# A change to a kernel

A Trainium2 kernel in raw Bass. Each change is traced through the code before it is run; then its result is given, and at the end why.

## The inputs

From the reference program:

~~~python
D_MODEL = 1024
BATCH = 1
SEQ = 512
DEPTH = 1
N_MEM = 256
RMS_EPS = 1e-6
GN_EPS = 1e-5
ATT_HEADS = 8
ATT_HEAD_DIM = 64
ATT_WIDTH = ATT_HEADS * ATT_HEAD_DIM
ROT_DIM = ATT_HEAD_DIM // 4
ROPE_THETA = 500000.0
DILATED_PATTERNS = ((128, 1), (512, 4), (2048, 16))
RET_HEADS = 4
RET_HEAD_DIM = 128
RET_WIDTH = RET_HEADS * RET_HEAD_DIM
RET_CHUNK = 128
RET_ROPE_THETA = 10000.0
MIX_WIDTH = ATT_WIDTH + RET_WIDTH
IN_PROJ_WIDTH = 3 * ATT_WIDTH + 4 * RET_WIDTH
XATT_HEADS = 4
XATT_HEAD_DIM = D_MODEL // XATT_HEADS
FFN_HIDDEN = -(-(8 * D_MODEL) // (3 * 256)) * 256
DEPTH_2 = 2
HEAD_DIM = 64
LRU_WIDTH = D_MODEL // 2
LRU_BLOCKS = LRU_WIDTH // HEAD_DIM
SB_HEADS = D_MODEL // 256
FOX_HEADS = D_MODEL // 256
SB_WIDTH = SB_HEADS * HEAD_DIM
FOX_WIDTH = FOX_HEADS * HEAD_DIM
D_MIX = LRU_WIDTH + SB_WIDTH + FOX_WIDTH
CONV_WIDTH = 4
LRU_C = 8.0
D_FF = 2816
Q_BLOCK = 128
N_SUB = 3
EPS = 1e-6
N_IN = sum(SPLIT_SIZES)
_drawn_inputs = setup_inputs
def setup_inputs(seed=0):
    out = dict(first_inputs(seed))
    for name, value in second_inputs(seed + 1).items():
        if name != "x":
            out[name + "_2"] = value
    return out
def setup_inputs(seed=0):
    import zlib
    import numpy as np
    out = dict(_drawn_inputs(seed))
    spreads = {}
    factors = {'b_ada_2': 2.966,
     'b_fgate_2': 47.184,
     'conv_b_2': 5.288,
     'b_rgate_2': 63.413,
     'b_igate_2': 24.999,
     'g_qk_2': 5.613}
    for name, (base, spread) in spreads.items():
        noise = np.random.default_rng([zlib.crc32(name.encode()), seed]).standard_normal(out[name].shape)
        drawn = base * np.exp(spread * noise) if base else spread * noise
        out[name] = __import__('jax').numpy.asarray(drawn.astype(out[name].dtype))
    for name, factor in factors.items():
        out[name] = (out[name] * factor).astype(out[name].dtype)
    return out
~~~

## The kernel

This version passes the check below. Parts that the changes do not touch are left out, as marked.

~~~python
from collections import deque
from contextlib import ExitStack
import numpy as np
import concourse.bass as bass
from concourse import mybir
F32 = mybir.dt.float32
F32R = mybir.dt.float32r
ALU = mybir.AluOpType
ACT = mybir.ActivationFunctionType
AX = mybir.AxisListType
D = 1024
S = 512
KT = 8
TT = 4
NMEM = 256
FF = 2816
HALF = 11
# ... lines 18 to 20 left out
C_ID, C_TRI, C_NT, C_NONE, C_SADD, C_CADD, C_SMUL, C_PA, C_PR, C_SEL, C_ONE = (
    0, 128, 640, 768, 896, 1024, 1152, 1280, 1408, 1536, 1538)
CB_W = 1540
# ... lines 24 to 50 left out
    for at, dim, theta, width in ((0, 16, 500000.0, 64), (2, 128, 10000.0, 128)):
# ... lines 52 to 95 left out
class Queues:
# ... lines 97 to 100 left out
        self.done = {}
# ... lines 102 to 120 left out
    def put(self, engine, op, after, sem, by, args, kw):
# ... lines 122 to 129 left out
        if sem is not None:
            self.count[sem] = self.count.get(sem, 0) + by
        self.todo[engine].append((op, args, kw, flat, sem, by))
# ... lines 133 to 135 left out
        if sem is not None:
            self.done[(sem, self.count[sem])] = self.clock[unit] + (2.0 if unit == "dma" else 0.0)
        return (sem, self.count[sem]) if sem is not None else None
    def pe(self, op, after, *args, mark=False, **kw):
        return self.put("pe", op, after, "pe" if mark else None, 1, args, kw)
    def act(self, op, after, *args, **kw):
        return self.put("act", op, after, "act", 1, args, kw)
    def table(self, name):
        self.put("act", op_preload, (), None, 0, (name,), {})
    def dve(self, op, after, *args, **kw):
        return self.put("dve", op, after, "dve", 1, args, kw)
    def pool(self, op, after, *args, **kw):
        return self.put("pool", op, after, "pool", 1, args, kw)
    def dma(self, sem, op, after, *args, engine="sp", **kw):
        return self.put(engine, op, after, sem, 16, args, kw)
# ... lines 151 to 156 left out
    def last(self, *engines):
        return [(e, self.count[e]) for e in engines if self.count.get(e)]
    def run(self, name, engine, sems):
        seen = {}
        for op, args, kw, after, sem, by in self.todo[name]:
# ... lines 162 to 164 left out
            for s in sorted(need):
                if seen.get(s, 0) < need[s]:
                    engine.wait_ge(sems[s], need[s])
                    seen[s] = need[s]
            ins = op(engine, *args, **kw)
            if sem is not None:
                ins.then_inc(sems[sem], by)
def build(nc, I, out):
    Q = Queues()
    base = (nc.sbuf_base + 127) // 128 * 128
    TB = 2048
    def at(name, off_bytes, shape, dt=F32):
        return nc.alloc_sbuf_tensor_at(name, shape, dt, offset=base + off_bytes)
    X = at("X", 0, [128, KT, S])
    HH = at("HH", 8 * TB, [128, KT, S], F32R)
    HL = at("HL", 16 * TB, [128, KT, S], F32R)
    NS, NW, SLAB = 3, 3, 2048
    WS = at("WS", 24 * TB, [128, NS, SLAB])
    WH = at("WH", 36 * TB, [128, NW, SLAB], F32R)
    WL = at("WL", 48 * TB, [128, NW, SLAB], F32R)
    coff = [60 * TB]
    def const(name, shape, dt=F32):
# ... lines 187 to 190 left out
    CB = const("CB", [128, CB_W])
    ACC = const("ACC", [128, 512])
    PC = const("PC", [128, 340])
# ... lines 194 to 196 left out
    NSM = 6
    SD = const("SD", [128, NSM, 16])
    RC = const("RC", [128, NSM, 16])
    CC = const("CC", [128, 8])
    CS = const("CS", [128, 8])
    EPS = const("EPS", [128, 4])
    SM = const("SM", [128, 4, 4])
    LAM = const("LAM", [128, 4, 4])
    FG = const("FG", [128, 6, 16])
    BF = const("BF", [128, 4])
    R0 = 66
    def region(name, t, shape, dt=F32):
# ... lines 209 to 211 left out
    SQ = region("SQ", 33, [128, 2, S])
    TM = region("TM", 35, [128, 2, S])
    XTM = region("XTM", 0, [128, TT, D])
    PR = region("PR", 20, [128, 5, 128])
    AQ = region("AQ", 0, [128, 4, S])
    AK = region("AK", 4, [128, 4, S])
    RG = region("RG", 4, [128, 4, S])
    AV = region("AV", 8, [128, TT, 512])
    RQ = region("RQ", 12, [128, 4, S])
# ... lines 221 to 226 left out
    MH = region("MH", 0, [128, KT, NMEM], F32R)
    ML = region("ML", 4, [128, KT, NMEM], F32R)
# ... lines 229 to 235 left out
    GH = region("GH", 0, [128, HALF, S], F32R)
    GL = region("GL", 11, [128, HALF, S], F32R)
    Y1 = region("Y1", 22, [128, KT, S])
    SG = region("SG", 30, [128, 2, S])
    FXQ = region("FXQ", 0, [128, 2, S])
    FXK = region("FXK", 2, [128, 2, S])
    FXV = region("FXV", 4, [128, TT, 256])
    SBQ = region("SBQ", 6, [128, 2, S])
    SBK = region("SBK", 8, [128, 2, S])
    SBV = region("SBV", 10, [128, TT, 256])
    LA = region("LA", 12, [128, 4, S])
    LB = region("LB", 16, [128, 4, S])
    LC = region("LC", 20, [128, 4, S])
    FB = region("FB", 24, [128, 4, S])
    LD = region("LD", 6, [128, 4, S])
# ... lines 251 to 260 left out
    PB = [nc.alloc_psum_tensor(f"PB{i}", [128, 512], F32) for i in range(8)]
    free = {b: None for b in range(8)}
    ring = deque([0, 1, 2, 3])
    held = set()
    def take(hold=False):
        b = next(x for x in ring if x not in held)
        ring.remove(b)
        ring.append(b)
        if hold:
            held.add(b)
        return b
    def let_go(b, tok):
        free[b] = tok
        held.discard(b)
    ident = CB[:, C_ID:C_ID + 128]
    def f(ap):
        return ap.bitcast(F32)
    def mm(out_, l, r, start, stop, *after, mark=False, skip=False):
        return Q.pe(op_matmul, (*after,), out_, l, r, start=start, stop=stop, skip_group_check=skip, mark=mark)
# ... lines 280 to 287 left out
    class Task:
        def __init__(self, gen):
            self.gen, self.need, self.over, self.steps = gen, None, False, 0
        def at(self):
            return asks(self.need)
        def step(self):
            try:
                self.need = next(self.gen)
                self.steps += 1
            except StopIteration:
                self.over = True
    class Window:
        def __init__(self, gens, width, gate=None):
# ... lines 301 to 312 left out
        def step(self):
            best = min(self.options(), key=lambda x: x[0])
            t = best[1]
            if t is None:
                t = Task(self.rest.popleft())
                self.live.append(t)
                self.begun += 1
            t.step()
            if t.over:
                self.live.remove(t)
            self.over = not self.rest and not self.live
    chains = {}
    def chain(name, work):
        chains.setdefault(name, deque()).append(work if isinstance(work, Window) else Task(work))
    def best():
        for c in chains.values():
            while c and c[0].over:
                c.popleft()
        live = [(c[0].at(), n) for n, c in chains.items() if c]
        return min(live) if live else (None, None)
    def pump(most=3):
        for _ in range(most):
# ... lines 335 to 341 left out
    def drain(*names):
        while True:
            at_, name = best()
            if name is None or (names and not any(chains.get(n) for n in names)):
                return
            assert at_ < BLOCKED
            chains[name][0].step()
    def run(gen):
        for _ in gen:
            pump()
    def force(known):
        while not known():
            at_, name = best()
            assert name is not None and at_ < BLOCKED
            chains[name][0].step()
    items = []
    def w_cols(w, c0, n, kt=KT):
# ... lines 359 to 422 left out
    def emit_dma():
# ... lines 424 to 427 left out
        kind, src, dims = order[i]
        s = i % NS
        if kind == "ada":
            dst = WS[:, s, :].rearrange("p (k n) -> p k n", k=4)
        elif kind == "w2":
            dst = WS[:, s, 0:2048].rearrange("p (k t c) -> p k t c", k=KT, t=2)
        else:
            dst = WS[:, s, 0:dims[0] * dims[1]].rearrange("p (k c) -> p k c", k=dims[0])
# ... lines 436 to 443 left out
    def flush_ada():
        while pend:
            l, n, tok = pend.pop(0)
# ... lines 447 to 451 left out
            bias = PC[:, 196 + 72 * l + 4 * n:196 + 72 * l + 4 * n + 4]
# ... lines 453 to 455 left out
        yield [x[2] for x in pend]
        flush_ada()
    def emit_use():
        i = pos["use"]
        pos["use"] += 1
        kind, src, dims = order[i]
# ... lines 462 to 477 left out
        else:
# ... lines 479 to 482 left out
            hi = Q.act(op_activation, (ws_in[s], wh_free[h],), WH[:, h, 0:n], WS[:, s, 0:n], ACT.Copy)
            lo = Q.dve(op_tensor_tensor, (ws_in[s], hi, wh_free[h],), WL[:, h, 0:n], WS[:, s, 0:n], f(WH[:, h, 0:n]), ALU.subtract)
# ... lines 485 to 490 left out
    def next_slab():
# ... lines 492 to 497 left out
        kind, _, dims = weights[i]
# ... lines 499 to 511 left out
        mm(out_, wh, xl, False, False, skip=skip)
        return mm(out_, wl, xh, False, stop, mark=mark, skip=skip)
# ... lines 514 to 516 left out
        return mm(out_, xl, wh, False, stop, mark=mark)
    def proj_fm(ntile, xh, xl, xt, evac, kouter, ntok=S, m0=0, unit=2, ks=tuple(range(KT))):
# ... lines 519 to 522 left out
        for c, (k, m) in enumerate(seq):
            first, last = k == ks[0], k == ks[-1]
# ... lines 525 to 533 left out
    def proj_tm(ntok, xh, xl, xt, evac):
        i, vh, vl, wt = next_slab()
        for b2 in range(ntok // 2):
            b = take(True)
            for u in range(2):
                j = 2 * b2 + u
                for k in range(KT):
                    t = mm3_x(PB[b][:, u * 256:(u + 1) * 256], xh[:, k, j * 128:(j + 1) * 128],
                              xl[:, k, j * 128:(j + 1) * 128], vh[:, k, :], vl[:, k, :],
                              k == 0, k == KT - 1, wt, xt[k], free[b] if k == 0 and u == 0 else None,
                              mark=(k == KT - 1))
                    if k % 4 == 3:
                        yield
# ... lines 547 to 552 stand in the diff
                   first and j == 0, last and j == ntok - 1, tok, cb_in,
                   free[b] if first and j == 0 else None, mark=(j == ntok - 1), skip=True)
        return t
# ... lines 556 to 565 stand in the diff
        for j in range(ntok):
            for g in range(ng):
                c = j * ng + g
# ... lines 569 to 574 stand in the diff
    sq_free = [None, None]
# ... lines 576 to 581 stand in the diff
        sqn[0] += 1
        t = Q.act(op_activation, (tok, sq_free[i],), SQ[:, i, :], src, ACT.Square)
        return i, t
    def watch(tile, toks, sqs, least=1):
        for m in range(KT):
            if len(toks) <= max(m, least - 1):
                yield lambda m=m: len(toks) > max(m, least - 1)
                yield toks[m]
            i = min(m, 1)
            sq = Q.act(op_activation, (toks[m], sq_free[i]), SQ[:, i, :], tile(m), ACT.Square)
            if 0 < m < KT - 1:
                total = sq_free[1] = Q.pool(op_tensor_tensor, (sq, total), SQ[:, 0, :], SQ[:, 0, :], SQ[:, 1, :],
                                            ALU.add)
            else:
                total = sq
            if m == KT - 2:
                yield total
                add_stat(0, total, 6, True, False)
        yield sq
        sqs.append(add_stat(1, sq, 6, False, True))
    def add_stat(i, t, b, first, last):
        u = stat(SQ[:, i, :], b, one, 1, first, t, last=last)
        sq_free[i] = u
        return u
# ... lines 606 to 619 stand in the diff
            if s_col is None:
                hi = Q.act(op_activation, (ts[k], h_free), HH[:, k, :], TM[:, i, :], ACT.Copy)
            else:
                hi = Q.act(op_activation, (ts[k], h_free, par), HH[:, k, :], TM[:, i, :], ACT.Identity, bias=s_col(k))
            if k + 1 < KT:
                scaled(k + 1)
            if s_col is None:
                lo = Q.dve(op_tensor_tensor, (ts[k], hi), HL[:, k, :], TM[:, i, :], f(HH[:, k, :]), ALU.subtract)
            else:
                lo = Q.dve(op_scalar_tensor_tensor, (ts[k], hi), out=HL[:, k, :], in0=TM[:, i, :], scalar=s_col(k),
                           in1=f(HH[:, k, :]), op0=ALU.add, op1=ALU.subtract)
            h_tok_[k] = h_tok[k] = [hi, lo]
            yield
    def rms_x():
# ... lines 634 to 636 left out
        a = Q.act(op_activation, (u, eps_tok), SD[:, s, 0:TT], SD[:, s, 12:16], ACT.Sqrt, bias=EPS[:, 0:1],
                  scale=1.0 / D)
        r = Q.dve(op_reciprocal, (a,), RC[:, s, 0:TT], SD[:, s, 0:TT])
        rt = spread(5, s, 1, r)
        yield from make_h(gcol("pre_mix_g"), None, 5, rt, pc_tok)
    def rms_h(tok, a_col, s_col, par, sb=6, rb=5):
        s, r = root(sb, TT, 1.0 / D, 0, tok)
        yield r
        rt = spread(rb, s, 1, r)
        yield from make_h(a_col, s_col, rb, rt, par)
    def split_into(k, src, tok):
        hi = Q.act(op_activation, (tok,), HH[:, k, :], src, ACT.Copy)
        lo = Q.dve(op_tensor_tensor, (tok, hi,), HL[:, k, :], src, f(HH[:, k, :]), ALU.subtract)
        h_tok[k] = [hi, lo]
    x_in = [Q.dma(f"x{j}", op_dma_start, (), XTM[:, j, :], I["x"][0, j * 128:(j + 1) * 128, :])
            for j in range(2)]
    cb_in = Q.dma("cb", op_dma_start, (), CB[:, :], I["c_b"], engine="act")
    cc_in = Q.dma("cc", op_dma_start, (), CC[:, :], I["c_2"].rearrange("o (p k) -> p (o k)", k=8), engine="act")
    x_in += [Q.dma(f"x{j}", op_dma_start, (), XTM[:, j, :], I["x"][0, j * 128:(j + 1) * 128, :])
             for j in range(2, 4)]
    z_tok = Q.pool(op_memset, (), PR[:, :, :], 0.0)
# ... lines 658 to 664 stand in the diff
        rows(0, at_row, I[name][0].rearrange("(a b) -> a b", b=128))
        gains[name] = at_row
        at_row += 8
    for name in ("attn_gn_g", "ret_gn_g"):
        rows(0, at_row, I[name][0].rearrange("(a b) -> a b", b=128))
# ... lines 670 to 675 stand in the diff
            nonlocal at_row
            rows(1 + l, at_row, v)
            P2[(name, l)] = 64 + 66 * l + at_row
            at_row += n
        add("g_norm", I["g_norm_2"][l].rearrange("j (a b) -> (j a) b", b=128), 24)
        add("conv_w", I["conv_w_2"][l].rearrange("j (a b) -> (j a) b", b=128), 16)
        for nm in ("conv_b_2", "b_rgate_2", "b_igate_2", "lru_lambda_2"):
# ... lines 683 to 689 stand in the diff
    msk_in = Q.dma("ct", op_dma_start, (), MSK[:, :], I["c_t"][:, T_MASK:T_MASK + 512], engine="act")
    rope_in = Q.dma("ct", op_dma_start, (), ROPE[:, :, :], I["c_t"][:, T_ROPE:T_DEC].rearrange("p (a b) -> p a b", a=4), engine="act")
    for _ in range(NS):
        emit_dma()
    e0 = Q.dve(op_memset, (), EPS[:, 0:1], RMS_EPS)
    e0 = Q.dve(op_memset, (), EPS[:, 1:2], GN_EPS)
    eps_tok = Q.dve(op_memset, (), EPS[:, 2:3], 1.0)
    cs_tok = Q.act(op_activation, (cc_in,), CS[:, :], CC[:, :], ACT.Silu)
    for j in range(TT):
        for hf in range(2):
            t = Q.act(op_activation, (x_in[j], sq_free[hf]), SQ[:, hf, :], XTM[:, j, hf * 512:(hf + 1) * 512],
                      ACT.Square, accum_out=SD[:, 0, 4 + 2 * j + hf:5 + 2 * j + hf])
            sq_free[hf] = t
    st = t
    for m in range(KT):
        b = take()
        for j in range(TT):
            t = Q.pe(op_transpose, (x_in[j], cb_in, free[b] if j == 0 else None,), PB[b][:, j * 128:(j + 1) * 128], XTM[:, j, m * 128:(m + 1) * 128], ident, mark=(j == TT - 1))
        if m % 2:
            x_tok[m] = free[b] = Q.act(op_activation, (t,), X[:, m, :], PB[b][:, :], ACT.Copy)
# ... lines 710 to 725 stand in the diff
    def after(need, fn):
        yield need
        fn()
    def rope_out(dst, table, perm, banks, key):
        def evac(m, ps, t):
            i = rope_n[0] % 2
            rope_n[0] += 1
            c = Q.act(op_activation, (t, sq_free[i], Q.last("dve"),), SQ[:, i, :], ps, ACT.Copy)
            def rest():
                bk = banks[i % len(banks)] if banks else take()
# ... lines 736 to 761 left out
    def soft_attention(items, score, n_of, ss, pt, finish, sbanks):
# ... lines 763 to 765 left out
        def item(it, h, i):
# ... lines 767 to 770 left out
            tok = score(h, i, sb, ss[a], SM[:, sm, :], ssf[a])
# ... lines 772 to 785 left out
    def dil_score(h, i, sb, sst, sm, f1):
        n = 128 * (i + 1)
        po, m = 64 * (h % 2), h // 2
        t = mm(PB[sb][:, 0:n], AQ[po:po + 64, m, i * 128:(i + 1) * 128], AK[po:po + 64, m, 0:n], True, True,
               rp["aq", m], rp["ak", m], free[sb], mark=True)
        a = Q.dve(op_tensor_tensor_reduce, (t, msk_in, f1), out=sst[:, 0:n], in0=PB[sb][:, 0:n], in1=MSK[:, 512 - n:512], scale=0.125, scalar=-3e38,
            op0=ALU.add, op1=ALU.max, accum_out=sm[:, 0:1])
        free[sb] = a
        g = Q.dve(op_tensor_scalar, (a,), sm[:, 1:2], sm[:, 0:1], -1.0, None, ALU.mult)
        x = Q.act(op_activation, (g,), sst[:, 0:n], sst[:, 0:n], ACT.Exp, bias=sm[:, 1:2],
# ... lines 796 to 813 stand in the diff
            for j in range(blocks):
                t = mm(PB[7][po:po + 64, i * 128:(i + 1) * 128], v[:, j, h * 64:(h + 1) * 64],
                       ptt[:, j * 128:(j + 1) * 128], j == 0, j == blocks - 1, tok,
                       [rp[k] for k in vkeys(h)], free[7] if h % 2 == 0 and i == TT - 1 else None,
                       mark=(j == blocks - 1))
            if h % 2 == 1 and i == 0:
                an[key, m] = free[7] = Q.act(op_activation, (t,), dst[:, m, :], PB[7][:, :], ACT.Copy)
            return t
        return finish
    SSX = region("SSX", 25, [128, 2, S])
# ... lines 824 to 831 left out
    drain("rope")
# ... lines 833 to 843 left out
    def ret():
        ssf = [rope_done, rope_done]
        def item(it, h, j):
# ... lines 847 to 849 left out
            if j == 0 and 1 <= h < 3:
                dec_free[(h + 1) % 2] = Q.last("dve")
                load_dec(h + 1)
            t = mm(PB[sb][:, 0:n], RK[:, h, j * 128:(j + 1) * 128], RQ[:, h, j * 128:S], True, True,
                   rp["rq", h], rp["rk", h], free[sb], mark=True)
            sc = free[sb] = Q.dve(op_tensor_tensor, (t, dec_in[h], ssf[it % 2]), TM[:, it % 2, 0:n], PB[sb][:, 0:n],
                                  DEC[:, h % 2, 0:n], ALU.mult)
            yield [sc, lambda: j > 0 or h == 0 or ("r", h - 1) in rp]
            t = mm(PB[6][:, j * 128:S], RV[:, j, h * 128:(h + 1) * 128], TM[:, it % 2, 0:n], j == 0, j == 3,
                   sc, rp["rv", h // 2, 0], rp["rv", h // 2, 1], free[6] if j == 0 else None, mark=True)
            ssf[it % 2] = t
# ... lines 861 to 896 stand in the diff
    for c in range(2):
        run(proj_fm(2, HH, HL, h_tok, rg_out, False, m0=2 * c))
    h_free = Q.last("pe")
# ... lines 900 to 908 stand in the diff
            split_into(4 + h, RQ[:, h, :], [g, h_free])
    chain("h", mix_h())
    y_tok = {}
    def y_evac(dst, toks):
        def evac(m, ps, t):
            y_tok[m] = Q.act(op_activation, (t,), dst[:, m, :], ps, ACT.Copy)
            toks.append(y_tok[m])
            return y_tok[m]
        return evac
    def post(src, gname, a_col, s_col, par, sqs):
# ... lines 919 to 921 left out
        rt = spread(5, s, 1, r)
        last = None
# ... lines 924 to 931 left out
        for m in range(KT):
# ... lines 933 to 939 left out
            last = (q, sq)
# ... lines 941 to 944 left out
    def mem_load():
# ... lines 946 to 955 left out
        v = Q.act(op_activation, (u,), SD[:, s, 0:2], SD[:, s, 8:10], ACT.Sqrt, bias=EPS[:, 0:1],
                                         scale=1.0 / D)
# ... lines 958 to 961 left out
        for k in range(KT):
# ... lines 963 to 965 left out
            hi = Q.act(op_activation, (p, w,), MH[:, k, :], PB[bk][:, 0:NMEM], ACT.Copy,
                                                   scale=col(gains["mem_norm_g"] + k))
            lo = Q.dve(op_scalar_tensor_tensor, (hi, w,), out=ML[:, k, :], in0=PB[bk][:, 0:NMEM], scalar=col(gains["mem_norm_g"] + k),
# ... lines 969 to 978 left out
    sqs, yt = [], []
# ... lines 980 to 984 left out
    drain()
# ... lines 986 to 999 left out
    drain()
# ... lines 1001 to 1004 left out
    def x_score(h, i, sb, sst, sm, f1):
# ... lines 1006 to 1010 left out
        x = Q.act(op_activation, (g, f1,), sst[:, 0:NMEM], PB[sb][:, 0:NMEM], ACT.Exp, bias=sm[:, 1:2],
                                         scale=1.0 / 16, accum_out=sm[:, 2:3])
        free[sb] = x
# ... lines 1014 to 1039 left out
    sqs, yt = [], []
# ... lines 1041 to 1045 left out
    drain()
# ... lines 1047 to 1050 left out
    def ffn(down_evac):
        for half in range(2):
# ... lines 1053 to 1096 left out
            for m in range(4, 8):
                i, vh, vl, wt = next_slab()
                b = take(True)
                for k in range(HALF):
                    t = mm3_w(PB[b][:, :], vh[:, k, :], vl[:, k, :], GH[:, k, :], GL[:, k, :], k == 0,
                              k == HALF - 1, wt, g_tok[k], free[b] if k == 0 else None,
                              mark=(k == HALF - 1 or m == 7))
# ... lines 1104 to 1116 left out
    sqs, yt = [], []
    chain("w", watch(lambda m: Y1[:, m, :], yt, sqs, 4))
    run(ffn(ffn1_evac))
    drain()
    flush_ada()
    def mod_cols(l):
        g0 = P2["g_norm", l]
# ... lines 1124 to 1139 left out
        def evac(m, ps, t, whole=True):
# ... lines 1141 to 1146 left out
    def ffn2(j, want):
        sqs, xt = [], []
# ... lines 1149 to 1152 left out
        drain()
# ... lines 1154 to 1157 left out
    def mixer2(l):
        hdone = []
        an.clear()
        rp.clear()
        w_done = Q.last("pe", "act", "dve")
# ... lines 1163 to 1198 left out
        def fgates():
# ... lines 1200 to 1206 left out
            for h in range(4):
# ... lines 1208 to 1210 left out
                fx["k", h] = free[bk] = Q.act(op_activation, (t, w_done,), FB[:, h, :], PB[bk][:, :], ACT.Copy,
                                              scale=-1.0)
                yield None
            fx["gates"] = t
        chain("s", fgates())
        def fm_out(dst, key, scale=1.0, more=()):
            def evac(m, ps, t):
                an[key, m] = Q.act(op_activation, (t, w_done, list(more)), dst[:, m, :], ps, ACT.Copy, scale=scale)
                return an[key, m]
            return evac
        def tm_out1(dst, key, *more):
            def evac(b2, ps, t):
# ... lines 1223 to 1257 stand in the diff
            mm(PB[sb][:, 0:n], FXQ[po:po + 64, m, i * 128:(i + 1) * 128], FXK[po:po + 64, m, 0:n], True, False,
               an["fq", m], an["fk", m], free[sb])
            t = mm(PB[sb][:, n - 128:n], ident, CB[:, C_CADD:C_CADD + 128], False, True, mark=True)
            a = Q.dve(op_tensor_tensor_reduce, (t, fx["k", h], fx["gates"], f1), out=sst[:, 0:n], in0=PB[sb][:, 0:n],
                      in1=FB[:, h, 0:n], scale=0.125, scalar=-3e38, op0=ALU.add, op1=ALU.max, accum_out=sm[:, 0:1])
            free[sb] = a
            fq = FG[:, 5, 4 * i + h:4 * i + h + 1]
            g = Q.dve(op_tensor_tensor, (a, fx["q"]), sm[:, 3:4], sm[:, 0:1], fq, ALU.add)
            g = Q.dve(op_tensor_tensor, (g,), sm[:, 1:2], fq, sm[:, 3:4], ALU.subtract)
            x = Q.act(op_activation, (g,), sst[:, 0:n], sst[:, 0:n], ACT.Exp, bias=sm[:, 1:2],
                                             accum_out=sm[:, 2:3])
            return norm_rows(sst, sm, n, x)
        cw, cbias = P2["conv_w", l], P2["conv_b_2", l]
        lx = {}
        def lx_out(m, ps, t):
            lx[m] = Q.act(op_activation, (t, w_done,), LA[:, m, :], ps, ACT.Copy)
            return lx[m]
        def conv(m):
            t = Q.act(op_activation, (lx[m], w_done, pc_tok), LB[:, m, :], LA[:, m, :], ACT.Identity,
                      bias=col(cbias + m), scale=col(cw + 12 + m))
            for s_ in range(1, 4):
                t = Q.dve(op_scalar_tensor_tensor, (t,), out=LB[:, m, s_:S], in0=LA[:, m, 0:S - s_],
                          scalar=col(cw + (3 - s_) * 4 + m), in1=LB[:, m, s_:S], op0=ALU.mult, op1=ALU.add)
            lx["u", m] = t
        def lru():
            for m in range(4):
                yield lambda m=m: m in lx
# ... lines 1285 to 1292 stand in the diff
                    lx[g, m] = free[bk] = Q.act(op_activation, (t, w_done), dst[:, m, :], PB[bk][:, :], ACT.Sigmoid,
                                                bias=col(P2[bias, l] + m))
            gates.append(Q.last("pe"))
            for m in range(4):
                lx["iu", m] = Q.dve(op_tensor_tensor, (lx[1, m], gates[0]), LB[:, m, :], LB[:, m, :], LA[:, m, :],
                                    ALU.mult)
            for m in range(4):
                lx["a", m] = Q.act(op_activation, (lx[0, m], w_done, lamt), LD[:, m, :], LC[:, m, :], ACT.Exp,
                                   scale=LAM[:, 1, m:m + 1])
                lx["t", m] = Q.act(op_activation, (lx["a", m], lamt), LC[:, m, :], LC[:, m, :], ACT.Tanh,
                                   scale=LAM[:, 3, m:m + 1])
                a_ = Q.dve(op_tensor_tensor, (lx["a", m], lx["iu", m]), LA[:, m, :], LD[:, m, :], LD[:, m, :],
# ... lines 1305 to 1312 stand in the diff
            for m in range(4):
                t = Q.dve(op_tensor_tensor, (lx["r", m],), LB[:, m, :], LB[:, m, :], LA[:, m, :], ALU.mult)
                lx["h", m] = Q.dve(op_tensor_tensor_scan, (t, lx["t", m]), LC[:, m, :], LD[:, m, :], LB[:, m, :],
                                   0.0, ALU.mult, ALU.add)
                if m == 3:
                    lru_done.append(lx["h", 3])
                yield None
        def sb_items():
            offs = {3: 1152, 2: 896, 1: 512, 0: 0}
            st_free, w_free, sp_free = [None, None], [None, None], [None]
            spt = {}
            def item(it, h, j):
# ... lines 1325 to 1343 left out
                t = mm(PB[bk][:, 0:n], CB[:, C_NT:C_NT + 128], SP[:, o:o + n], False, j == 3, v,
                       mark=(j == 3), skip=True)
# ... lines 1346 to 1352 left out
                if j == 0:
                    sp_free[0] = t
                yield w
                p = mm(PB[6][po:po + 64, j * 128:S], SBV[:, j, h * 64:(h + 1) * 64], SW[:, it % 2, 0:n], j == 3,
                       j == 0, w, rp["sv", 0], rp["sv", 1], free[6] if h % 2 == 0 and j == 3 else None, mark=True,
                       skip=True)
                w_free[it % 2] = p
                if h % 2 and j == 0:
                    an["so", m] = free[6] = Q.act(op_activation, (p,), SBQ[:, m, :], PB[6][:, :], ACT.Copy)
            return [item(4 * h + 3 - j, h, j) for h in range(4) for j in (3, 2, 1, 0)]
        gates, lru_done = [], []
# ... lines 1364 to 1425 stand in the diff
            fox_done.append(Q.last("pe", "act", "dve"))
            yield None
        chain("s", Window(soft_attention(
            [(h, i) for h in range(4) for i in (3, 2, 1, 0)], fox_score, lambda i: 128 * (i + 1),
            [FS[:, 0, :], FS[:, 1, :], FS2], [FP[:, 0, :], FP[:, 1, :]],
            head_pair_finish(FXV, lambda h: [("fv", 0), ("fv", 1)], FXQ, "fo"), (4,)), 3))
        chain("s", fox_end())
        run(proj_fm(2, HH, HL, h_tok, fm_out(SBQ, "sq", 0.125, lru_done), False))
        run(proj_fm(2, HH, HL, h_tok, fm_out(SBK, "sk", 1.0, lru_done), False))
        run(proj_tm(TT, HH, HL, h_tok, tm_out1(SBV, "sv", gates)))
        chain("b", Window(sb_items(), 2))
        while not fox_done:
            chains["s"][0].step()
            best()
# ... lines 1440 to 1453 stand in the diff
        if l:
            mt = mod_cols(1)
            chain("s", rms_h(sqs[-1], a2(0), s2(1, 0), mt))
            stale()
        sqs = ffn2(0, True)
        chain("s", rms_h(sqs[-1], a2(1), s2(l, 1), mt))
        stale()
        sqs = mixer2(l)
        chain("s", rms_h(sqs[-1], a2(2), s2(l, 2), mt))
        stale()
        sqs = ffn2(2, l == 0)
# ... lines 1465 to 1479 left out
    with ExitStack() as ctx:
# ... lines 1481 to 1483 left out
        def _(e):
# ... lines 1485 to 1487 left out
        def _(e):
            Q.run("pool", e, sems)
        @block.scalar
        def _(e):
            Q.run("act", e, sems)
        @block.vector
        def _(e):
            Q.run("dve", e, sems)
        @block.tensor
        def _(e):
# ... lines 1498 to 1518 left out
~~~

## The check

Each version is built for the chip and then run in the instruction-level simulator with its race detector on. The run must end, and the outputs must be finite and agree with the reference within bounds. A version can fail by a data race, a semaphore race, a deadlock, NaN or inf, wrong values, a read of memory that it has not written, or a refusal by the build. The simulator fills memory that was never written with NaN and refuses most reads of bytes that still belong to an earlier tile. The race detector takes semaphore waits and drains, with what follows from them, as order. Queue order serves between TensorE's matmuls and transposes, except in the row-tile case below; on another engine it does not order a compute instruction's write after an earlier compute instruction's read, whatever the distance. It also counts as data races, when nothing orders them, two engines on one PSUM bank and 32-partition quadrant, reads included; two matmuls from different row tiles of one tiling mode into one bank and quadrant; and two Pool instructions in which different Q7 cores both read or both write the same 16 partitions, the cores being counted from each operand's start partition. A wait on an engine's compute instruction covers its earlier compute instructions. Most reads of SBUF or PSUM bytes last written under another tensor's name are refused, padding included.

## Change 1, to the kernel above

~~~diff
--- before.py
+++ after.py
@@ -547,6 +547,8 @@
             done_slab(i, t)
             let_go(b, evac(b2, PB[b][:, :].rearrange("p (u c) -> p u c", u=2), t))
     small = [0]
+    rc_read = [None] * NSM
+    hread = [None]
     def stat(tile, b, sel, ng, first, tok, col=0, ntok=TT, last=True):
         for j in range(ntok):
             t = mm(PB[b][:, col + j * ng:col + (j + 1) * ng], tile[:, j * 128:(j + 1) * 128], sel,
@@ -556,10 +558,10 @@
     def root(b, n, scale, eps, tok):
         s = small[0] % NSM
         small[0] += 1
-        a = Q.act(op_activation, (tok, eps_tok, Q.last("dve"),), SD[:, s, 0:n], PB[b][:, 0:n], ACT.Sqrt, bias=EPS[:, eps:eps + 1],
-                                         scale=scale)
+        a = Q.act(op_activation, (tok, eps_tok, rc_read[s]), SD[:, s, 0:n], PB[b][:, 0:n], ACT.Sqrt,
+                  bias=EPS[:, eps:eps + 1], scale=scale)
         free[b] = a
-        r = Q.dve(op_reciprocal, (a, Q.last("pe"),), RC[:, s, 0:n], SD[:, s, 0:n])
+        r = Q.dve(op_reciprocal, (a, rc_read[s]), RC[:, s, 0:n], SD[:, s, 0:n])
         return s, r
     def spread(b, s, ng, tok, ntok=TT):
         w = 128 // ng
@@ -569,6 +571,7 @@
                 t = mm(PB[b][g * w:(g + 1) * w, j * 128:(j + 1) * 128], RC[:, s, c:c + 1].to_broadcast([128, w]),
                        ident, True, True, tok, free[b] if j == 0 else None,
                        mark=(j == ntok - 1 and g == ng - 1))
+        rc_read[s] = t
         return t
     one = CB[:, C_ONE:C_ONE + 1]
     x_tok = [None] * KT
@@ -576,6 +579,7 @@
     h_tok = [None] * KT
     def stale():
         h_tok[:] = [None] * KT
+        hread[0] = Q.last("pe", "act", "dve", "pool")
     sqn = [0]
     def square(src, tok):
         i = sqn[0] % 2
@@ -606,14 +610,14 @@
     def make_h(a_col, s_col, rb, rt, par):
         ts = {}
         def scaled(k):
-            ts[k] = Q.dve(op_scalar_tensor_tensor, (rt, x_tok[k], par, Q.last("act") if k == 0 else None,
+            ts[k] = Q.dve(op_scalar_tensor_tensor, (rt, x_tok[k], par, hread[0] if k == 0 else None,
                           h_tok_[k - 2] if k > 1 else None),
                           out=TM[:, k % 2, :], in0=X[:, k, :], scalar=a_col(k), in1=PB[rb][:, :], op0=ALU.mult,
                           op1=ALU.mult)
             if k == KT - 1:
                 free[rb] = ts[k]
         h_tok_ = {}
-        h_free = Q.last("pe", "dve")
+        h_free = hread[0]
         scaled(0)
         for k in range(KT):
             i = k % 2
@@ -658,7 +662,7 @@
     pr = []
     at_row = 0
     def rows(tile, r0, v, w=128):
-        pr.append(Q.dma("pr", op_dma_start, (z_tok,), PR[r0:r0 + v.shape[0], tile, 0:v.shape[1]], v, engine="act"))
+        pr.append(Q.dma("pr" if tile else "pr0", op_dma_start, (z_tok,), PR[r0:r0 + v.shape[0], tile, 0:v.shape[1]], v, engine="pool"))
     gains = {}
     for name in ("pre_mix_g", "post_mix_g", "pre_mem_g", "post_mem_g", "mem_norm_g", "pre_ffn_g",
                  "post_ffn_g"):
@@ -670,6 +674,7 @@
         gains[name] = at_row
         at_row += 4
     P2 = {}
+    pr0_tok = pr[-1]
     for l in range(2):
         at_row = 0
         def add(name, v, n):
@@ -683,7 +688,7 @@
             add(nm, I[nm][l].rearrange("(a b) -> a b", b=128), 4)
         add("g_mix", I["g_mix_out_2"][l].rearrange("(a b) -> a b", b=128), 8)
         for u in range(2):
-            pr.append(Q.dma("pr", op_dma_start, (z_tok,), PR[at_row:at_row + 2, 1 + l, 64 * u:64 * u + 64], I["g_qk_2"][l], engine="act"))
+            pr.append(Q.dma("pr", op_dma_start, (z_tok,), PR[at_row:at_row + 2, 1 + l, 64 * u:64 * u + 64], I["g_qk_2"][l], engine="pool"))
         P2[("g_qk", l)] = 64 + 66 * l + at_row
         rows(3 + l, 0, I["b_ada_2"][l].rearrange("(a b) -> a b", b=128))
     pr_tok = pr[-1]
@@ -710,16 +715,24 @@
         else:
             x_tok[m] = free[b] = Q.dve(op_tensor_copy, (t,), X[:, m, :], PB[b][:, :])
     use_until(1)
-    widths = [(0, 0, 64), (1, 64, 66), (2, 130, 66), (3, 196, 72), (4, 268, 72)]
-    b = 4
-    for tl, c0, w in widths:
-        t = Q.pe(op_transpose, (pr_tok, z_tok, cb_in, free[4],), PB[4][:, 0:128], PR[:, tl, :], ident, mark=True)
-        pc_tok = free[4] = Q.dve(op_tensor_copy, (t,), PC[:, c0:c0 + w], PB[4][:, 0:w])
+    t = Q.pe(op_transpose, (pr0_tok, z_tok, cb_in), PB[4][:, 0:128], PR[:, 0, :], ident, mark=True)
+    pc_tok = free[4] = Q.dve(op_tensor_copy, (t,), PC[:, 0:64], PB[4][:, 0:64])
+    def params():
+        nonlocal pc_tok
+        t = None
+        for n, (tl, c0, w) in enumerate([(1, 64, 66), (2, 130, 66), (3, 196, 72), (4, 268, 72)]):
+            t = Q.pe(op_transpose, (pr_tok, z_tok, cb_in, free[6] if n == 0 else None), PB[6][:, n * 128:(n + 1) * 128],
+                     PR[:, tl, :], ident, mark=n == 3)
+        for n, (tl, c0, w) in enumerate([(1, 64, 66), (2, 130, 66), (3, 196, 72), (4, 268, 72)]):
+            pc_tok = free[6] = Q.dve(op_tensor_copy, (t,), PC[:, c0:c0 + w], PB[6][:, n * 128:n * 128 + w])
+        yield None
     def col(c):
         return PC[:, c:c + 1]
     def gcol(name):
         return lambda k: col(gains[name] + k)
     chain("s", rms_x())
+    force(lambda: h_tok[0] is not None)
+    Task(params()).step()
     rp = {}
     rope_n = [0]
     tm_free = [None, None]
@@ -796,18 +809,30 @@
                                          accum_out=sm[:, 2:3])
         return norm_rows(sst, sm, n, x)
     an = {}
-    def att_norm(m, src, gain, key, dst=None):
-        yield lambda: (key, m) in an
-        yield an[key, m]
-        i, t = square(src[:, m, :], an[key, m])
-        yield t
-        u = stat(SQ[:, i, :], 5, CB[:, C_SEL:C_SEL + 2], 2, True, t)
-        sq_free[i] = u
-        s, r = root(5, 2 * TT, 1.0 / 64, 0, u)
+    def many_norm(tiles, wait, scale, done):
+        sd = FG[:, 0:2, :].rearrange("p a b -> p (a b)")
+        rc = FG[:, 2:4, :].rearrange("p a b -> p (a b)")
+        for n, (src, key, m, _) in enumerate(tiles):
+            yield lambda key=key, m=m: (key, m) in an
+            i, t = square(src[:, m, :], an[key, m])
+            yield t
+            u = stat(SQ[:, i, :], 5, CB[:, C_SEL:C_SEL + 2], 2, n == 0, t, col=8 * n, last=n == 3)
+            sq_free[i] = u
+        yield wait
+        a_ = free[5] = Q.act(op_activation, (u, eps_tok, Q.last("dve")), sd, PB[5][:, 0:32], ACT.Sqrt,
+                             bias=EPS[:, 0:1], scale=scale)
+        r = Q.dve(op_reciprocal, (a_,), rc, sd)
         yield r
-        rt = spread(5, s, 2, r)
-        an["n", m] = free[5] = Q.dve(op_scalar_tensor_tensor, (rt, t, pc_tok, Q.last("dve"),), out=src[:, m, :], in0=src[:, m, :], scalar=gain, in1=PB[5][:, :], op0=ALU.mult, op1=ALU.mult)
-        yield
+        for n, (src, key, m, g) in enumerate(tiles):
+            for j in range(TT):
+                for u2 in range(2):
+                    c = 8 * n + 2 * j + u2
+                    t = mm(PB[5][u2 * 64:(u2 + 1) * 64, j * 128:(j + 1) * 128],
+                           FG[:, 2 + c // 16, c % 16:c % 16 + 1].to_broadcast([128, 64]), ident, True, True, r,
+                           free[5] if j == 0 else None, mark=(j == TT - 1 and u2 == 1))
+            done[key, m] = free[5] = Q.dve(op_scalar_tensor_tensor, (t, pc_tok, u), out=src[:, m, :],
+                                           in0=src[:, m, :], scalar=g, in1=PB[5][:, :], op0=ALU.mult, op1=ALU.mult)
+            yield done[key, m]
     def head_pair_finish(v, vkeys, dst, key):
         def finish(h, i, ptt, tok, blocks):
             po, m = 64 * (h % 2), h // 2
@@ -861,36 +886,44 @@
             if j == 3:
                 rp["r", h] = free[6] = Q.act(op_activation, (t,), RQ[:, h, :], PB[6][:, :], ACT.Copy)
         return [item(4 * h + j, h, j) for h in range(4) for j in range(4)]
-    def ret_norm(h):
-        yield lambda: ("r", h) in rp
-        yield rp["r", h]
-        u = stat(RQ[:, h, :], 5, one, 1, True, rp["r", h])
-        s = small[0] % NSM
+    def ret_norm():
+        sv = small[0] % NSM
         small[0] += 1
-        c = Q.dve(op_tensor_scalar, (u,), RC[:, s, 0:TT], PB[5][:, 0:TT], 1.0 / 128, None, ALU.mult)
-        free[5] = c
-        yield c
-        rt = spread(5, s, 1, c)
-        d = free[5] = Q.dve(op_tensor_tensor, (rt, rp["r", h],), RQ[:, h, :], RQ[:, h, :], PB[5][:, :], ALU.subtract)
-        i, t = square(RQ[:, h, :], d)
-        yield t
-        u = stat(SQ[:, i, :], 5, one, 1, True, t)
-        sq_free[i] = u
-        s, r = root(5, TT, 1.0 / 128, 1, u)
+        vb = 5
+        for h in range(4):
+            yield lambda: ("r", h) in rp
+            s = small[0] % NSM
+            small[0] += 1
+            b = take(True)
+            u = stat(RQ[:, h, :], b, one, 1, True, rp["r", h])
+            c = Q.dve(op_tensor_scalar, (u, rc_read[s]), RC[:, s, 0:TT], PB[b][:, 0:TT], 1.0 / 128, None, ALU.mult)
+            free[b] = c
+            yield c
+            rt = spread(b, s, 1, c)
+            d = Q.dve(op_tensor_tensor, (rt, rp["r", h]), RQ[:, h, :], RQ[:, h, :], PB[b][:, :], ALU.subtract)
+            let_go(b, d)
+            i, t = square(RQ[:, h, :], d)
+            yield t
+            u = stat(SQ[:, i, :], vb, one, 1, h == 0, t, col=4 * h, last=h == 3)
+            sq_free[i] = u
+        a = free[vb] = Q.act(op_activation, (u, eps_tok, rc_read[sv]), SD[:, sv, 0:16], PB[vb][:, 0:16], ACT.Sqrt,
+                             bias=EPS[:, 1:2], scale=1.0 / 128)
+        r = Q.dve(op_reciprocal, (a, rc_read[sv]), RC[:, sv, 0:16], SD[:, sv, 0:16])
         yield r
-        rt = spread(5, s, 1, r)
-        v = free[5] = Q.dve(op_scalar_tensor_tensor, (rt, t, d,), out=RQ[:, h, :], in0=RQ[:, h, :], scalar=col(gains["ret_gn_g"] + h), in1=PB[5][:, :],
-            op0=ALU.mult, op1=ALU.mult)
-        rp["rn", h] = v
+        for h in range(4):
+            for j in range(TT):
+                rt = mm(PB[5][:, j * 128:(j + 1) * 128], RC[:, sv, 4 * h + j:4 * h + j + 1].to_broadcast([128, 128]),
+                        ident, True, True, r, free[5] if j == 0 else None, mark=j == TT - 1)
+            v = free[5] = Q.dve(op_scalar_tensor_tensor, (rt, t, d), out=RQ[:, h, :], in0=RQ[:, h, :],
+                                scalar=col(gains["ret_gn_g"] + h), in1=PB[5][:, :], op0=ALU.mult, op1=ALU.mult)
+            rp["rn", h] = v
+            yield v
+        rc_read[sv] = rt
     chain("r", Window(ret(), 2))
-    chain("n", att_norm(0, AQ, col(gains["attn_gn_g"] + 0), "a"))
-    for m in range(4):
-        if m:
-            chain("n", att_norm(m, AQ, col(gains["attn_gn_g"] + m), "a"))
-    for h in range(4):
-        chain("n", ret_norm(h))
+    chain("n", many_norm([(AQ, "a", m, col(gains["attn_gn_g"] + m)) for m in range(4)], None, 1.0 / 64, rp))
+    chain("n", ret_norm())
     def rg_out(m, ps, t):
-        rp["rg", m] = Q.act(op_activation, (t, dil_done,), RG[:, m, :], ps, ACT.Silu)
+        rp["rg", m] = Q.act(op_activation, (t, dil_done,), RG[:, m, :], ps, ACT.Copy)
         return rp["rg", m]
     force(lambda: ("a", 3) in an)
     dil_done = Q.last("pe", "dve")
@@ -900,9 +933,12 @@
     stale()
     def mix_h():
         for m in range(4):
-            yield lambda: ("n", m) in an
-            yield an["n", m]
-            split_into(m, AQ[:, m, :], [an["n", m], h_free])
+            yield lambda: ("a", m) in rp
+            yield rp["a", m]
+            split_into(m, AQ[:, m, :], [rp["a", m], h_free])
+        yield rp["rg", 3]
+        for m in range(4):
+            rp["rg", m] = Q.act(op_activation, (rp["rg", m],), RG[:, m, :], RG[:, m, :], ACT.Silu)
         for h in range(4):
             yield lambda: ("rn", h) in rp
             g = Q.dve(op_tensor_tensor, (rp["rn", h], rp["rg", h]), RQ[:, h, :], RQ[:, h, :], RG[:, h, :], ALU.mult)
@@ -1223,35 +1259,6 @@
                 rp[key, b2] = Q.act(op_activation, (t, w_done, list(more)), dst[:, 2 * b2:2 * b2 + 2, :], ps, ACT.Copy)
                 return rp[key, b2]
             return evac
-        def fx_norm():
-            gq = P2["g_qk", l]
-            tiles = [(FXQ, "fq", 0, gq), (FXK, "fk", 0, gq + 1), (FXQ, "fq", 1, gq), (FXK, "fk", 1, gq + 1)]
-            for n, (src, key, m, _) in enumerate(tiles):
-                yield lambda key=key, m=m: (key, m) in an
-                i, t = square(src[:, m, :], an[key, m])
-                yield t
-                u = stat(SQ[:, i, :], 6, CB[:, C_SEL:C_SEL + 2], 2, n == 0, t, col=8 * n, last=n == 3)
-                sq_free[i] = u
-            yield lambda: ("r", 3) in lx
-            sd = FG[:, 0:2, :].rearrange("p a b -> p (a b)")
-            rc = FG[:, 2:4, :].rearrange("p a b -> p (a b)")
-            a_ = free[6] = Q.act(op_activation, (u, eps_tok, w_done), sd, PB[6][:, 0:32], ACT.Sqrt,
-                                 bias=EPS[:, 0:1], scale=1.0 / 64)
-            r = Q.dve(op_reciprocal, (a_,), rc, sd)
-            yield r
-            for n, (src, key, m, g) in enumerate(tiles):
-                bk = (6, 5)[n % 2]
-                for j in range(TT):
-                    for u2 in range(2):
-                        c = 8 * n + 2 * j + u2
-                        t = mm(PB[bk][u2 * 64:(u2 + 1) * 64, j * 128:(j + 1) * 128],
-                               FG[:, 2 + c // 16, c % 16:c % 16 + 1].to_broadcast([128, 64]), ident, True, True, r,
-                               free[bk] if j == 0 else None, mark=(j == TT - 1 and u2 == 1))
-                an[key, m] = free[bk] = Q.dve(op_scalar_tensor_tensor, (t, pc_tok, u), out=src[:, m, :],
-                                              in0=src[:, m, :], scalar=col(g), in1=PB[bk][:, :], op0=ALU.mult,
-                                              op1=ALU.mult)
-                an["n", key, m] = True
-                yield None
         def fox_score(h, i, sb, sst, sm, f1):
             n = 128 * (i + 1)
             po, m = 64 * (h % 2), h // 2
@@ -1285,8 +1292,8 @@
                 conv(m)
                 yield None
             for g, dst, bias in ((0, LC, "b_rgate_2"), (1, LA, "b_igate_2")):
-                yield lx["u", 3]
                 for m in range(4):
+                    yield lx["u", m]
                     bk = take()
                     t = mm(PB[bk][:, :], BD[:, g, m, :], LB[:, m, :], True, True, bd_in, bz, lx["u", m],
                            free[bk], mark=True)
@@ -1305,8 +1312,7 @@
                            ALU.mult)
                 lx["m", m] = Q.dve(op_scalar_tensor_tensor, (a_, lx["t", m]), out=LA[:, m, :], in0=LA[:, m, :],
                                    scalar=1.0, in1=LC[:, m, :], op0=ALU.add, op1=ALU.mult)
-                if m % 2:
-                    yield None
+                yield None
             for m in range(4):
                 lx["r", m] = Q.act(op_activation, (lx["m", m],), LA[:, m, :], LA[:, m, :], ACT.Sqrt)
             yield None
@@ -1364,62 +1370,70 @@
         def lg_out(m, ps, t):
             lx["g", m] = Q.act(op_activation, (t, fox_done), LG[:, m, :], ps, ACT.Copy)
             return lx["g", m]
-        def tail():
-            gm = P2["g_mix", l]
-            parts = [(LC, 4, 0, 0, "ly"), (FXQ, 2, 6, 6, "fo"), (SBQ, 2, 4, 4, "so")]
+        gm = P2["g_mix", l]
+        def part_norm(parts, bank, early, need):
+            s = small[0] % NSM
+            small[0] += 1
+            for n, (src, width, _, _, key) in enumerate(parts):
+                for m in range(width):
+                    yield need(key, m)
+                    i_, t = square(src[:, m, :], an[key, m])
+                    yield t
+                    u = stat(SQ[:, i_, :], bank, one, 1, n == 0 and m == 0, t, col=4 * n,
+                             last=n == len(parts) - 1 and m == width - 1)
+                    sq_free[i_] = u
+            for n, (_, width, _, _, _) in enumerate(parts):
+                a_ = Q.act(op_activation, (u, eps_tok, rc_read[s]), SD[:, s, 4 * n:4 * n + 4],
+                           PB[bank][:, 4 * n:4 * n + 4], ACT.Sqrt, bias=EPS[:, 0:1], scale=1.0 / (128 * width))
+            free[bank] = a_
+            if early:
+                Q.table("natural_log_exp_and_others")
+            r = Q.dve(op_reciprocal, (a_, rc_read[s]), RC[:, s, 0:4 * len(parts)], SD[:, s, 0:4 * len(parts)])
+            yield r
+            for n, (src, width, g0, k0, key) in enumerate(parts):
+                for j in range(TT):
+                    rt = mm(PB[bank][:, j * 128:(j + 1) * 128],
+                            RC[:, s, 4 * n + j:4 * n + j + 1].to_broadcast([128, 128]), ident, True, True, r,
+                            free[bank] if j == 0 else None, mark=(j == TT - 1))
+                for m in range(width):
+                    i_ = m % 2
+                    t = Q.dve(op_scalar_tensor_tensor, (rt, an[key, m], pc_tok, tm_read[i_]),
+                              out=TM[:, i_, :], in0=src[:, m, :], scalar=col(gm + g0 + m), in1=PB[bank][:, :],
+                              op0=ALU.mult, op1=ALU.mult)
+                    hi = Q.act(op_activation, (t, hdone), HH[:, k0 + m, :], TM[:, i_, :], ACT.Copy)
+                    lo = Q.dve(op_tensor_tensor, (hi, t, hdone), HL[:, k0 + m, :], TM[:, i_, :],
+                               f(HH[:, k0 + m, :]), ALU.subtract)
+                    tm_read[i_] = [hi, lo]
+                    h_tok[k0 + m] = [hi, lo]
+                    yield None
+                free[bank] = t
+            rc_read[s] = rt
+        def gelus():
+            yield lambda: ("g", 3) in lx
+            yield lx["g", 3]
             for m in range(4):
                 g = Q.act(op_activation, (lx["g", m],), LG[:, m, :], LG[:, m, :], ACT.Gelu_apprx_tanh)
                 an["ly", m] = Q.dve(op_tensor_tensor, (lx["h", m], g), LC[:, m, :], LC[:, m, :], LG[:, m, :],
                                     ALU.mult)
-            for n, (src, width, _, _, key) in enumerate(parts):
-                for m in range(width):
-                    i_, t = square(src[:, m, :], an[key, m])
-                    u = stat(SQ[:, i_, :], 6, one, 1, n == 0 and m == 0, t, col=4 * n, last=n == 2 and m == 1)
-                    sq_free[i_] = u
-            s = small[0] % NSM
-            small[0] += 1
-            for c0, c1, width in ((0, 4, 4), (4, 12, 2)):
-                a_ = Q.act(op_activation, (u, eps_tok, Q.last("dve")), SD[:, s, c0:c1], PB[6][:, c0:c1], ACT.Sqrt,
-                           bias=EPS[:, 0:1], scale=1.0 / (128 * width))
-            free[6] = a_
-            r = Q.dve(op_reciprocal, (a_, Q.last("pe")), RC[:, s, 0:12], SD[:, s, 0:12])
-            spr = []
-            for n in range(3):
-                bk = (7, 5, 4)[n]
-                for j in range(TT):
-                    t = mm(PB[bk][:, j * 128:(j + 1) * 128],
-                           RC[:, s, 4 * n + j:4 * n + j + 1].to_broadcast([128, 128]), ident, True, True, r,
-                           free[bk] if j == 0 else None, mark=(j == TT - 1))
-                spr.append((bk, t))
-            c = 0
-            for (src, width, g0, k0, key), (bk, rt) in zip(parts, spr):
-                for m in range(width):
-                    i_ = c % 2
-                    c += 1
-                    t = Q.dve(op_scalar_tensor_tensor, (rt, an[key, m], pc_tok, Q.last("act") if c == 1 else None),
-                              out=TM[:, i_, :],
-                              in0=src[:, m, :], scalar=col(gm + g0 + m), in1=PB[bk][:, :], op0=ALU.mult, op1=ALU.mult)
-                    hi = Q.act(op_activation, (t, hdone,), HH[:, k0 + m, :], TM[:, i_, :], ACT.Copy)
-                    lo = Q.dve(op_tensor_tensor, (hi, t, hdone,), HL[:, k0 + m, :], TM[:, i_, :],
-                               f(HH[:, k0 + m, :]), ALU.subtract)
-                    h_tok[k0 + m] = [hi, lo]
-                free[bk] = t
-            yield None
+        def known(key, m):
+            return lambda: (key, m) in an
+        tm_read = [hread[0], hread[0]]
         chain("l", lru())
         run(proj_fm(2, HH, HL, h_tok, lx_out, True))
         run(proj_fm(2, HH, HL, h_tok, lx_out, False, m0=2))
         Q.table("natural_log_exp_and_others")
         lam_consts()
         run(fgate_logits())
-        chain("s", fx_norm())
+        gq = P2["g_qk", l]
+        fn = {}
+        chain("s", many_norm([(FXQ, "fq", 0, col(gq)), (FXK, "fk", 0, col(gq + 1)), (FXQ, "fq", 1, col(gq)),
+                              (FXK, "fk", 1, col(gq + 1))], lambda: ("r", 3) in lx, 1.0 / 64, fn))
         run(proj_fm(2, HH, HL, h_tok, fm_out(FXQ, "fq"), False))
         run(proj_fm(2, HH, HL, h_tok, fm_out(FXK, "fk"), False))
         run(proj_tm(TT, HH, HL, h_tok, tm_out1(FXV, "fv")))
-        while not lru_done:
-            chains["l"][0].step()
-        while ("n", "fk", 1) not in an:
-            chains["s"][0].step()
-            best()
+        force(lambda: lru_done)
+        force(lambda: ("fk", 1) in fn)
+        an.update(fn)
         Q.table("natural_log_exp_and_others")
         fox_done = []
         def fox_end():
@@ -1440,14 +1454,17 @@
         for c in range(2):
             run(proj_fm(2, HH, HL, h_tok, lg_out, False, m0=2 * c))
         hdone.extend(Q.last("pe"))
-        drain()
-        chain("s", tail())
-        drain()
-        ring.append(3)
+        stale()
+        tm_read = [hread[0], hread[0]]
+        chain("l", gelus())
+        chain("l", part_norm([(LC, 4, 0, 0, "ly"), (FXQ, 2, 6, 6, "fo")], 7, True, known))
+        chain("b", part_norm([(SBQ, 2, 4, 4, "so")], 4, False, known))
         sqs, xt = [], []
-        chain("w", watch(lambda m: X[:, m, :], xt, sqs))
         for c in range(4):
             run(proj_fm(2, HH, HL, h_tok, x_add(1, xt), c == 0, m0=2 * c, ks=(0, 1, 2, 3, 6, 7, 4, 5)))
+            if c == 0:
+                ring.append(3)
+                chain("w", watch(lambda m: X[:, m, :], xt, sqs))
         drain()
         return sqs
     for l in range(2):
~~~

### Trace

1. Hunks in order.
 - `rc_read` (one token per `RC`/`SD` slot, `NSM` = 6) and `hread` are added.
 - `root` swaps `Q.last("dve")` and `Q.last("pe")` for `rc_read[s]`; `spread` records its last matmul there.
 - `stale` records all four engines in `hread[0]`; `make_h` uses it for `TM`, `HH`, `HL`.
 - Parameter DMAs move to the pool queue, tile 0 on semaphore `pr0`, the rest on `pr`.
 - Tile 0 is transposed in bank 4; tiles 1 to 4 later, in `params()`, in bank 6.
 - `many_norm` replaces `att_norm` and `fx_norm` (bank 5, `FG`). `ret_norm` is batched (bank 5 plus a ring bank). `rg_out` copies; `mix_h` applies Silu.
 - `lru` gets finer yields. `tail` becomes `gelus` plus two `part_norm` chains (banks 7 and 4, `SQ`, `TM`, `HH`, `HL`). `force` replaces step loops, and `ring.append(3)` moves behind c = 0.

2. DMAs: `pr0_tok = pr[-1]` is taken after the last `rows(0, ...)`, so it is the full `pr0` count. Every later `rows` call has tile 1 to 4 and uses `pr`; `pr_tok` is its full count. Both `g_qk_2` copies also use `pr`. All wait `z_tok` before overwriting zeros. The Trainium skill asks for the full increment before data is trusted; both waits are for totals. There is no cast, and the pool queue is legal. The semaphore allocation is left out; names are counted generically in `put`.

3. `params`: four fp32 transposes fill columns 0-127, 128-255, 256-383, 384-511 of bank 6, exactly 2 KiB. Nothing accumulates, so bit clearing between them is harmless. The n = 3 transpose is marked and each DVE copy waits `t`; no PE write meets a DVE read. Widths 66, 66, 72, 72 end at 340, the width of `PC`. `force(lambda: h_tok[0] is not None)` runs `rms_x` with the tile-0 token, and `pre_mix_g` lies in columns below 64. Could `PR` at unit 20 be overwritten first by an attention tile? The evacuations wait on a projection matmul issued after these transposes, and a wait on PE covers earlier PE work. Closed.

4. The tile-0 transpose drops `free[4]`. The printed earlier transposes take banks from `ring`, 0 to 3. What `use_until(1)` emits is left out; no printed line uses bank 4 earlier.

5. `root`: an old reader of `SD[s]` is the reciprocal, and an old reader of `RC[s]` is the spread matmul, which waited for that reciprocal. `rc_read[s]` orders both. `ret_norm` takes `sv` plus four slots, five of six, so no slot repeats among them. Its width 16 fits `[NSM, 16]`. It sets `rc_read[sv] = rt` at the end, and h = 0..3 go through `spread`. `mem_load`'s readers are partly left out; slot reuse comes much later, behind tokens that depend on its products.

6. `make_h`: is `hread[0]` old enough to miss a reader? In the final loop `chain("s", rms_h(...))` is followed at once by `stale()`, before the generator starts, so `hread` holds every instruction up to there. Work that `post` does afterwards on `X` or `TM` precedes the squares, the stats and hence `rt`, which `scaled(0)` waits for. For k = 1, the DVE queue has already passed the k = 0 wait. For k = 7, `h_tok_[5]` covers both readers of `TM[:, 1]`. Closed.

7. `many_norm`, bank 5: n = 0 starts the group, and columns 8n..8n+7 follow without start, so they overwrite cleared bits. n = 3 ends at column 31. `a_` waits `u`, the last PE write. The spread's first matmul waits `free[5]`, first `a_`, then each DVE read. u2 = 0 and 1 write different partition halves. `RC` is replaced by `FG` rows 2 and 3: c = 31 gives row 3, column 15. An old matmul reading `FG` was waited for by its DVE multiply, which `Q.last("dve")` covers. `w_done` is gone, but `u` is a later PE instruction than the PE work it named, and `Q.last("dve")` is later than its DVE part. In place on `src`: `u` follows every square and `t` follows `r`. The "n" and "s" chains each run in sequence, and `rms_h`, the other printed bank 5 user, precedes in "s". Closed.

8. `ret_norm`: the mean goes into held bank b, and the variance into bank 5 columns 4h. `c` waits `u`; `spread` waits `c`; `d` waits `rt`; `let_go(b, d)`. The final multiply waits the last `t` and last `d`, which cover all four heads. One held bank leaves three for projections that hold two. Silu in place waits the copy's token; `rp["rg", 3]` exists since both rg projections ran before `chain("h", ...)`.

9. `lru`: `yield lx["u", m]` names keys made by `conv`, all four run first. `LA[m]` is overwritten by the g = 1 sigmoid only after a matmul that waited `lx["u", m]`, so conv's reads are over.

10. Tail: `HH` writes wait `hdone`, the PE token after the last reading projection. The two `part_norm` chains share `tm_read`: each new `TM` write waits the last `[hi, lo]` of that slot, whichever chain made it. Banks: 7 belonged to fox, whose end precedes; 4 was the fox score bank. The sb score banks are left out; likely they are not 4 and 7, which fox uses. `ring.append(3)` comes after c = 0, which needs `h_tok[4]` and `h_tok[5]`, hence every sb item is issued.

11. `SQ` sharing: `square` takes `sqn % 2` and `sq_free` is updated only after a yield. Could chain "b" square twice while "l" sits between square and stat? If "l" takes slot 0 (token t1), "b" takes slot 1 with token t2 later on the same ACT queue. `best()` takes the smallest ready time, so "l" resumes at t1 and records `sq_free[0]` before "b" resumes. A tie would need `asks` to clamp to a clock; its lines are left out. Further, "l" has its six inputs ready while "b" waits for all sb items. The hazard is narrow but not closed by a printed line.

12. `watch` starts after c = 0, when all part squares are issued, and waits `sq_free`; bank 6 is free since sb has finished. `force` asserts only on blocked chains or when no chain is left; ("r", 3) and ("fk", 1) are reached by "l" and "s". `an.update(fn)` installs the normalised tokens before fox scores read them.

13. Weighing: no certain fault is found. The riskiest new access is `SQ` shared by two `part_norm` chains, ordered by `min(live)` in `best()` with increasing ACT tokens; next is `TM`, closed by `tm_read[i_] = [hi, lo]`. The forecast is a pass, with a data race as the alternative.

Verdict before the run: it passes the check (chance of passing: 73 in 100).

### Result

The version passed the check.

## Why change 1 passed

A near version read memory that it had not written, or went out of bounds:

~~~text
RuntimeError: Attempt to read data for sbuf tensor SD_61 (id: 18) accessed memory that's partially uninitialized
~~~

From that version to this one:

~~~diff
--- before.py
+++ after.py
@@ -1389,5 +1389,5 @@
             if early:
                 Q.table("natural_log_exp_and_others")
-            r = Q.dve(op_reciprocal, (a_, rc_read[s]), RC[:, s, 0:8], SD[:, s, 0:8])
+            r = Q.dve(op_reciprocal, (a_, rc_read[s]), RC[:, s, 0:4 * len(parts)], SD[:, s, 0:4 * len(parts)])
             yield r
             for n, (src, width, g0, k0, key) in enumerate(parts):
~~~

The easiest place to break was `part_norm`, which turns one fixed-width norm into a helper called with two parts in chain "l" and one part in chain "b". The removed `tail` filled `SD[:, s, c0:c1]` for 0 to 4 and 4 to 12, and its reciprocal read 0:12, so written and read widths matched. In `part_norm` the ACT loop writes `SD[:, s, 4 * n:4 * n + 4]` once per part: 8 columns for `LC` with `FXQ`, only 4 for `SBQ`. The reciprocal reads `SD[:, s, 0:4 * len(parts)]`, so 8 and 4 again.

The near version read `SD[:, s, 0:8]` in both calls. With one part, columns 4 to 7 of the slot were not written by that call, and the message names `SD_61` as partially uninitialized. The message does not name the call, but with two parts `4 * len(parts)` is 8, so the two versions differ only in the one-part call, and that is the call that stopped. The refusal of unwritten memory is the check's rule; the widths come from the code.

On the normal path the spreads read `RC` only at `4 * n + j` for existing parts, so the extra reciprocals would have had no consumer. Slot reuse is ordered by `rc_read[s]`, and `TM` by `tm_read[i_] = [hi, lo]`.

On a chip. No chip run of this version is shown, and a pass in the simulator leaves that open.

The trace in hindsight. The forecast was right. No step compared the `SD` columns that `part_norm` writes with those its reciprocal reads; step 5 checked slot order and the width of `ret_norm` only, and step 10 went to `HH`, `TM` and banks. The pass therefore rests partly on an unchecked point.

Step 7 is false in "`rms_h`, the other printed bank 5 user": `post` also has `rt = spread(5, s, 1, r)`, and `rms_x` passes bank 5 to `make_h`.

Steps 4, 5, 10 and 11 leaned on left-out lines: `use_until`, `mem_load`, the sb score banks and `asks`. The result shows no reported race on `SQ` in this build's order, which settles step 11's doubt for that run; other schedules are not run.

To carry over. When a fixed-width norm becomes a helper over a variable list of parts, compare for every call, the shortest list first, the columns written with the columns the next instruction reads.
